# A change to a kernel

A Trainium2 kernel in raw Bass. Each change is traced through the code before it is run; then its result is given, and at the end why.

## The inputs

From the reference program:

~~~python
D_MODEL = 1024
BATCH = 1
SEQ = 512
DEPTH = 2
CHUNK = 64
HEAD_DIM = 64
NORM_EPS = 1e-6
D_RWKV = D_MODEL // 2
N_RWKV_HEADS = D_RWKV // HEAD_DIM
D_CONV = D_MODEL // 2
CONV_WIDTH = 31
LORA_DECAY = 64
LORA_ICLR = 64
LORA_GATE = 128
GN_EPS = 1e-5 * HEAD_DIM
CONV_LN_EPS = 1e-5
COLS_RWKV = 3 * D_RWKV + LORA_DECAY + LORA_ICLR + LORA_GATE
COLS_A = COLS_RWKV + 2 * D_CONV
N_FOX_HEADS = D_MODEL // HEAD_DIM
D_FOX = N_FOX_HEADS * HEAD_DIM
COLS_C = 4 * D_FOX + N_FOX_HEADS
Q_BLOCK = 128
D_FF = 2816
N_A_LAYERS = (DEPTH + 1) // 2
N_C_LAYERS = DEPTH // 2
GRID_W = 64
ROPE_THETA = 10000.0
EPS = 1e-6
MLA_HEADS = 6
MLA_NOPE = 64
MLA_ROPE = 32
MLA_V = 64
MLA_Q_RANK = 256
MLA_KV_RANK = 128
GQA_HEADS = 6
GQA_KV_HEADS = 2
GQA_DIM = 64
GMLP_GROUPS = 4
GMLP_DIM = 64
GMLP_CHUNK = 128
W_A = MLA_HEADS * MLA_V
W_B = GQA_HEADS * GQA_DIM
W_C = GMLP_GROUPS * GMLP_DIM
D_MIX = W_A + W_B + W_C
D_IN = 1568
MEM_TOKENS = 256
MEM_HEADS = 4
MEM_DIM = 128
CONV_W = 3
def setup_inputs(seed=0):
    out = dict(first_inputs(seed))
    for name, value in second_inputs(seed + 1).items():
        if name != "x":
            out[name + "_2"] = value
    return out
def setup_inputs(seed=0):
    import zlib
    import numpy as np
    out = dict(_drawn_inputs(seed))
    spreads = {}
    factors = {'a_lnx_g': 5.072,
     'c_q_norm_g': 7.198,
     'c_k_norm_g': 7.938,
     'mla_q_norm_2': 8.0,
     'gqa_q_norm_2': 8.0,
     'gqa_k_norm_2': 8.0,
     'gmlp_v_norm_2': 5.163,
     'gmlp_b_s_2': 5.412,
     'mem_x_norm_2': 8.0,
     'mem_kv_norm_2': 8.0,
     'ffn_conv_b_2': 8.0}
    for name, (base, spread) in spreads.items():
        noise = np.random.default_rng([zlib.crc32(name.encode()), seed]).standard_normal(out[name].shape)
        drawn = base * np.exp(spread * noise) if base else spread * noise
        out[name] = __import__('jax').numpy.asarray(drawn.astype(out[name].dtype))
    for name, factor in factors.items():
        out[name] = (out[name] * factor).astype(out[name].dtype)
    return out
~~~

## The kernel

This version passes the check below. Parts that the changes do not touch are left out, as marked.

~~~python
from contextlib import ExitStack
import numpy as np
import concourse.bass as bass
from concourse import mybir
ALU = mybir.AluOpType
ACT = mybir.ActivationFunctionType
AX = mybir.AxisListType
F32 = mybir.dt.float32
F32R = mybir.dt.float32r
P128 = 128
T = 512
TT = T // P128
D = 1024
DT = D // P128
FF = 2816
FT = FF // P128
HD = 64
C = 32
NCH = T // C
NH = 8
NHP = NH // 2
# ... lines 22 to 34 left out
NVEC = 0
# ... lines 36 to 38 left out
CON_SPEC = [("ident", 128), ("ones", 128), ("blk", 128), ("causal", 128), ("mlow", C), ("mup", C),
            ("mupi", C), ("mupin", C), ("reset", T), ("cosa", TT * 16), ("sina", TT * 16),
# ... lines 41 to 46 left out
ZC = 1312
# ... lines 48 to 50 left out
          ("mixb", 0), ("mem", 0), ("ffnc", 0), ("mixb", 1), ("mem", 1), ("ffnc", 1)]
GROUPS = {"ffn": ((FT, 2), (DT, 3)), "mixa": ((22, 1), (DT, 1)), "mixc": ((12, 2), (1, 1), (4, 2), (DT, 1)),
          "mixb": ((4, 3), (1, 2), (DT, 1)), "mem": ((4, 1), (DT, 1)), "ffnc": ((FT, 2), (DT, 3))}
PANELS = {k: sum(n for n, _ in g) for k, g in GROUPS.items()}
PIECES = {k: sum(n * m for n, m in g) for k, g in GROUPS.items()}
def build(nc, dram, out, phases, final=True):
    ctx = ExitStack()
    with ctx:
        def sb(name, shape, dt=F32):
            t = ctx.enter_context(nc.sbuf_tensor(name, shape, dt))
            place[name] = nc.sbuf_base - 4 * int(np.prod(shape[1:]))
            return t
        place = {}
# ... lines 64 to 71 stand in the diff
        WLO = sb("WLO", [128, 2, PIECE], F32R)
        WK = sb("WK", [128, 38, T])
        RS = sb("RS", [128, 2, T])
        VEC = sb("VEC", [128, NVEC])
        VH = sb("VH", [128, 96])
        OMU = sb("OMU", [128, 18])
        CON = sb("CON", [128, NCON])
        ST = sb("ST", [128, 3, 64])
        AS = sb("AS", [128, 4, 8])
        NRM = sb("NRM", [128, 2, TT])
        PST = sb("PST", [128, 2, TT])
        PS = ctx.enter_context(nc.psum_tensor("PS", [128, 8, 512], F32))
        H_LO, HID_LO, WK_R = as_f32r("H_LO", H, "H"), as_f32r("HID_LO", HID, "HID"), as_f32r("WK_R", WK, "WK")
        SC_R = as_f32r("SC_R", SC, "SC")
        XHI = 30
        sems = {}
        def S(name):
            if name not in sems:
                sems[name] = ctx.enter_context(nc.semaphore(name))
            return sems[name]
        def vec(name, i, n=1):
            o = VEC_OFF[name]
            return VEC[:, o + i:o + i + n] if isinstance(i, int) else VEC[:, bass.ds(i + o, n)]
        def con(name):
            return CON[:, CON_OFF[name]:CON_OFF[name] + dict(CON_SPEC)[name]]
        ident, ones, blk = con("ident"), con("ones"), con("blk")
        def flat(region, a, n):
            return region[:].rearrange("p u t -> p (u t)")[:, a * T:a * T + n]
        plan = []
        base = {"P": 0, "N": 0, "norm": 0, "post": 0, "unit": 0, "mix": 0, "hidden": 0, "pair": 0, "out": 0}
        counts = {}
        for kind, idx in phases:
            n = counts.get(kind, 0)
            counts[kind] = n + 1
            plan.append((kind, idx, n, dict(base)))
# ... lines 107 to 153 left out
        def split_hi(act, slot, half, m):
            act.wait_ge(S(f"raw_loaded{slot}"), half * 16 + 16)
            if not isinstance(m, int) or m >= 2:
                act.wait_ge(S("piece_done"), m - 1)
            nc.scalar.activation(WHI[:, slot, :], RAW[:, slot, :], ACT.Copy).then_inc(S("w_hi"), 1)
# ... lines 159 to 259 left out
        def token_piece(pe, p, s_, hi, lo, ks, cols, first, last, tiles=TT):
# ... lines 261 to 284 left out
        def norm_square(act, pos, k):
            wait_x(act, pos, k)
            if pos < len(plan):
                gain = input_gain(*plan[pos][:2])
                nc.scalar.activation(WK_R[:, XHI + k, :], X[:, k, :], ACT.Copy, scale=gain(k)).then_inc(S("norm_hi"), 1)
            nc.scalar.activation(SC[:, k, :], X[:, k, :], ACT.Square).then_inc(S("norm_squares"), 1)
# ... lines 291 to 317 left out
        def running(dve, name, at, squares, sq_at, d):
            if 0 < d < DT - 1:
# ... lines 320 to 322 left out
                nc.vector.tensor_tensor(SC[:, 0, :], SC[:, 0, :], SC[:, d, :], ALU.add).then_inc(S(name), 1)
# ... lines 324 to 330 left out
        def norm_root(act, n, P0):
            act.wait_ge(S("norm_sum"), n + 1)
            nc.scalar.activation(NRM[:, 0, :], PS[:, 4 * (1 - P0 % 2) + 3, 0:T:128], ACT.Sqrt, bias=eps[:, 0:1], scale=1.0 / D).then_inc(S("norm_root"), 1)
        def norm_tree(dve, n):
            dve.wait_ge(S("norm_squares"), DT * (n + 1))
            for i, w in enumerate((4, 2, 1)):
                if i:
                    dve.wait_ge(S("norm_tree"), 3 * late_before[n] + i)
                nc.vector.tensor_tensor(SC[:, 0:w, :], SC[:, 0:w, :], SC[:, w:2 * w, :], ALU.add).then_inc(S("norm_tree"), 1)
# ... lines 340 to 348 left out
        def norm_copy(act, n, P0):
            act.wait_ge(S("norm_spread"), n + 1)
            nc.scalar.activation(RS[:, 1, :], PS[:, 4 * (1 - P0 % 2) + 2, :], ACT.Copy).then_inc(S("norm_rs"), 1)
# ... lines 352 to 381 left out
        def out_product(pe, kind, p, hi, lo, fresh, between=None):
# ... lines 383 to 451 left out
        def post_act(act, kind, where, m, pos, gain):
            n = len(out_pieces(kind))
            for d in range(DT):
# ... lines 455 to 460 left out
                nc.scalar.activation(SC[:, d, :], bank(p.slot), ACT.Square).then_inc(S("post_squares"), 1)
                if d < DT - 1:
                    nc.scalar.activation(F[:, d, :], bank(p.slot), ACT.Copy, scale=gain(d)).then_inc(S("panel_out"), 1)
# ... lines 464 to 467 left out
            nc.scalar.activation(PST[:, 0, :], PS[:, 4 * p.slot + 1, 0:T:128], ACT.Sqrt, bias=eps[:, 0:1], scale=1.0 / D).then_inc(S("post_root"), 1)
            nc.scalar.activation(F[:, DT - 1, :], bank(p.slot), ACT.Copy, scale=gain(DT - 1)).then_inc(S("panel_out"), 1)
        def post_dve(dve, kind, where, m):
# ... lines 471 to 484 left out
            def add(k):
                dve.wait_ge(S("post_scaled"), DT * m + k + 1)
                nc.vector.tensor_tensor(X[:, k, :], X[:, k, :], F[:, k, :], ALU.add).then_inc(S("x_post"), 1)
# ... lines 488 to 513 left out
        def res_dve(dve, kind, where, after):
            for d in range(DT):
# ... lines 516 to 519 left out
                nc.vector.tensor_tensor(X[:, d, :], X[:, d, :], bank(p.slot), ALU.add).then_inc(S("panel_out"), 1)
# ... lines 521 to 523 left out
        def parts_act(act, made, at, n, hi0):
            for k in range(n):
                made(act, k)
                nc.scalar.activation(WK_R[:, hi0 + k, :], H[:, k, :], ACT.Copy).then_inc(S("mix_hi"), 1)
        def parts_dve(dve, at, n, hi0):
            for k in range(n):
                dve.wait_ge(S("mix_hi"), at + k + 1)
                nc.vector.tensor_tensor(H_LO[:, k, :], H[:, k, :], WK_R[:, hi0 + k, :].bitcast(F32), ALU.subtract).then_inc(S("mix_lo"), 1)
# ... lines 532 to 548 left out
        def ffn_act(act, n, b):
            apart = late(b["norm"])
            def one(p):
# ... lines 552 to 561 left out
                gate = SC[:, p.slot, :]
# ... lines 563 to 566 left out
                nc.scalar.activation(at_tile(WK_R, 8, p.e), at_tile(HID, 0, p.e), ACT.Copy).then_inc(S("hidden_hi"), 1)
            panels(act, group(b, "ffn", 0), one, 0, 2)
            panels(act, group(b, "ffn", 0), one, 2)
        def ffn_dve(dve, n, b):
            apart = late(b["norm"])
            def one(p):
                first, second = p.is_first(), isinstance(p.e, int) and p.e == 1
                gate, up = SC[:, p.slot, :], SC[:, 2 + p.slot, :]
# ... lines 575 to 584 left out
                nc.vector.tensor_tensor(gate, bank(p.slot), RS[:, 1, :], ALU.mult).then_inc(S("gate_scaled"), 1)
# ... lines 586 to 588 left out
                nc.vector.tensor_tensor(up, bank(p.slot, 1), RS[:, 1, :], ALU.mult).then_inc(S("panel_out"), 1)
                dve.wait_ge(S("panel_out"), p.P + 1)
                dve.wait_ge(S("silu_done"), p.e + (FT * n + 1))
                nc.vector.tensor_tensor(at_tile(HID, 0, p.e), gate, up, ALU.mult).then_inc(S("hidden_made"), 1)
                dve.wait_ge(S("hidden_hi"), p.e + (FT * b["hidden"] + 1))
                nc.vector.tensor_tensor(at_tile(HID_LO, 0, p.e), at_tile(HID, 0, p.e), at_tile(WK_R, 8, p.e).bitcast(F32),
                                        ALU.subtract).then_inc(S("hidden_lo"), 1)
            panels(dve, group(b, "ffn", 0), one, 0, 2)
            panels(dve, group(b, "ffn", 0), one, 2)
        def hidden_fresh(b):
            return "hidden_hi", "hidden_lo", FT * b["hidden"]
        def hidden_hi(k):
            return WK_R[:, 8 + k, :]
        def hidden_lo(k):
            return HID_LO[:, k, :]
# ... lines 604 to 610 stand in the diff
                   first_tiles=first_tiles, first_tokens=first_tokens, norm_copy=norm_copy, NRM=NRM, RAW=RAW, WHI=WHI, WLO=WLO,
                   h_hi=h_hi, h_lo=h_lo, h_hi_t=h_hi_t, h_lo_t=h_lo_t, ahead=ahead, split_hi=split_hi, split_lo=split_lo,
                   parts_act=parts_act, parts_dve=parts_dve, sb=sb, cones=cones, token_spread=token_spread,
                   out_panel=out_panel, out_product=out_product, memn_dram=memn_dram, kv_dram=kv_dram)
        for kind, maker in makers().items():
            if any(p[0] == kind for p in phases):
                mods[kind] = maker(env)
        def following(pos):
            if pos + 1 < len(plan):
                return pos + 1, plan[pos + 1][3]["norm"]
            return (pos + 1, NN) if final else None
        block = ctx.enter_context(nc.Block())
        @block.sync
        def _(sp):
            sp.dma_start(VEC[:], dram["vec"]).then_inc(S("vec_loaded"), 16)
            for i in range(DT // 2):
                sp.dma_start(X[:, 2 * i:2 * i + 2, :], dram["x"][:, 2 * i:2 * i + 2, :]).then_inc(S(f"x_loaded{i}"), 16)
# ... lines 628 to 630 left out
            for pos, (kind, idx, n, b) in enumerate(plan):
# ... lines 632 to 635 left out
            if final:
                for i in range(DT // 2):
                    sp.wait_ge(S("out_made"), 2 * i + 2)
                    sp.dma_start(out[:, 2 * i:2 * i + 2, :], H[:, 2 * i:2 * i + 2, :]).then_inc(S("stored"), 16)
                sp.wait_ge(S("stored"), 16 * (DT // 2))
            else:
# ... lines 642 to 644 left out
                sp.dma_start(out, X[:]).then_inc(S("stored"), 16)
                sp.wait_ge(S("stored"), 16)
        @block.gpsimd
        def _(pool):
            for i, v in enumerate((EPS, 1.0, GN_EPS, LN_EPS)):
                nc.gpsimd.memset(eps[:, i:i + 1], v).then_inc(S("eps_set"), 1)
            for pos, (kind, idx, n, b) in enumerate(plan):
# ... lines 652 to 656 left out
        def _(act):
# ... lines 658 to 662 left out
            for pos, (kind, idx, n, b) in enumerate(plan):
# ... lines 664 to 677 left out
        def _(dve):
            dve.wait_ge(S("vec_loaded"), 16)
            nc.vector.tensor_scalar(VH[:], vec("ng", 0, 96), 0.5, None, ALU.mult).then_inc(S("half_gains"), 1)
            nc.vector.tensor_scalar(OMU[:, 0:14], vec("mu", 0, 14), -1.0, 1.0, ALU.mult, ALU.add).then_inc(S("one_minus"), 1)
            nc.vector.tensor_scalar(OMU[:, 14:18], vec("k_a", 0, 4), -1.0, 1.0, ALU.mult, ALU.add).then_inc(S("one_minus"), 1)
# ... lines 683 to 737 left out
        self.P0, self.N0, self.e, self.P, self.N, self.half = P0, N0, e, P, N, half
# ... lines 739 to 755 left out
def memory_attention(env, spec):
    S, PS, AS, nc, ident = env["S"], env["PS"], env["AS"], env["nc"], env["ident"]
# ... lines 758 to 762 left out
    def pe(pe, U0, norm0, at):
        def scores(u):
            U = U0 + u
# ... lines 766 to 768 left out
        def turn(u):
            U = U0 + u
# ... lines 771 to 792 left out
    def act(act, U0):
        for u in range(N + 6):
            if 0 <= u - 3 < N:
# ... lines 796 to 799 left out
                nc.scalar.activation(PT(w % 3)[:, 0:n], PS[:, 3 + w % 2, 0:n], ACT.Copy).then_inc(S("at_copied"), 1)
            if u < N:
                U = U0 + u
# ... lines 803 to 807 left out
            if u >= 5 and (u - 5) % TT == TT - 1:
                h = (u - 5) // TT
                act.wait_ge(S("at_pv"), U0 + TT * (h + 1))
                nc.scalar.activation(spec["hi"](h), PS[:, 5 + h % 2, :], ACT.Copy).then_inc(S("mix_hi"), 1)
    def dve(dve, U0, at):
        for u in range(N + 6):
            if u < N:
                U = U0 + u
                dve.wait_ge(S("at_scores"), U + 1)
                nc.vector.reduce_max(stat(1, U), PS[:, u % 3, 0:n], AX.X, negate=True).then_inc(S("at_max"), 1)
# ... lines 818 to 828 left out
    return dict(pe=pe, act=act, dve=dve, n=N)
def pair_attention(env, spec):
    S, PS, AS, nc, ident = env["S"], env["PS"], env["AS"], env["nc"], env["ident"]
# ... lines 832 to 841 left out
    def pe(pe, U0, norm0, out0, free=None, beside=None, released=None):
        def scores(u):
            g, t, n = unit(u)
            U = U0 + u
# ... lines 846 to 854 left out
        def turn(u):
            g, t, n = unit(u)
            U = U0 + u
# ... lines 858 to 864 left out
        def pv(u):
            g, t, n = unit(u)
            U = U0 + u
# ... lines 868 to 887 left out
    def act(act, U0, out, beside=None):
        for u in range(N + 6):
            if 0 <= u - 3 < N:
# ... lines 891 to 895 left out
                nc.scalar.activation(spec["PT2"](w % 2)[:, :, 0:n], PS[:, 4:6, 0:n], ACT.Copy).then_inc(S("at_copied"), 1)
            if u < N:
                g, t, n = unit(u)
                U = U0 + u
# ... lines 900 to 910 left out
    def dve(dve, U0, late=None, beside=None, ready=None):
        for u in range(N + 7):
            if u < N:
                g, t, n = unit(u)
                U, banks = U0 + u, score_banks(u)
# ... lines 916 to 920 left out
                nc.vector.reduce_max(stat(1, U), PS[:, banks, 0:n], AX.X, negate=True).then_inc(S("at_max"), 1)
# ... lines 922 to 942 left out
    return dict(pe=pe, act=act, dve=dve, n=N)
def turning(env, name, nf, src, rows=None, banks=(7, 3)):
    S, PS, ident = env["S"], env["PS"], env["ident"]
# ... lines 946 to 954 left out
    def reader(eng, at, put):
        for f in range(nf):
            eng.wait_ge(S(name + "_turned"), at + f + 1)
            put(f, PS[0:rows(f), banks[f % 2], :]).then_inc(S(name + "_placed"), 1)
    return pe, reader
def make_ffnc(env):
    S, PS, HID, SC, H, vec, nc = (env[k] for k in ("S", "PS", "HID", "SC", "H", "vec", "nc"))
# ... lines 962 to 975 left out
    def act(act, idx, n, b):
        WK_R = env["WK_R"]
        def one(p, first=False, last=False):
# ... lines 979 to 992 left out
            nc.scalar.activation(SC[:, 4 * p.slot, :], SC[:, 4 * p.slot, :], ACT.Silu).then_inc(S("csilu_done"), 1)
# ... lines 994 to 996 left out
            nc.scalar.activation(at_tile(WK_R, 8, e), at_tile(HID, 0, e), ACT.Copy).then_inc(S("hidden_hi"), 1)
        ends_apart(act, env["group"](b, "ffnc", 0), one)
    def dve(dve, idx, n, b):
        WK_R, HID_LO = env["WK_R"], env["HID_LO"]
        def one(p, first=False, last=False):
# ... lines 1002 to 1009 left out
                scaled = nc.vector.tensor_tensor(z, bank(p.slot, part), env["RS"][:, 1, :], ALU.mult)
# ... lines 1011 to 1023 left out
            nc.vector.tensor_tensor(at_tile(HID, 0, e), SC[:, 4 * p.slot, :], SC[:, 4 * p.slot + 1, :], ALU.mult).then_inc(S("hidden_made"), 1)
# ... lines 1025 to 1030 left out
    return dict(sp=sp, pe=pe, act=act, dve=dve)
def make_mem(env):
    S, PS, WK, nc, flat = (env[k] for k in ("S", "PS", "WK", "nc", "flat"))
    bank = env["bank"]
    NHM = 4
    WK_R = env["WK_R"]
# ... lines 1037 to 1040 left out
    H_LO = env["H_LO"]
# ... lines 1042 to 1050 left out
    def pool(pool, idx, n, b):
# ... lines 1052 to 1054 left out
        pool.dma_start(flat(WK, 16, 4 * T), env["kv_dram"][idx]).then_inc(S("mem_loaded"), 16)
# ... lines 1056 to 1078 left out
            nc.vector.scalar_tensor_tensor(out=at_tile(WK, 12, p.e), in0=bank(p.slot), scalar=128 ** -0.5, in1=env["RS"][:, 1, :],
                                           op0=ALU.mult, op1=ALU.mult).then_inc(S("panel_out"), 1)
# ... lines 1081 to 1083 left out
    return dict(sp=sp, pool=pool, pe=pe, act=act, dve=dve, hi0=HI0)
def make_mixc(env):
    S, PS, SC, HID, WK, H, ST, vec, nc, flat = (env[k] for k in ("S", "PS", "SC", "HID", "WK", "H", "ST", "vec", "nc", "flat"))
# ... lines 1087 to 1090 left out
    WK_R, HID_LO, SC_R, H_LO = env["WK_R"], env["HID_LO"], env["SC_R"], env["H_LO"]
# ... lines 1092 to 1100 left out
    def products(g, t, n):
        qs = slice(128 * t, 128 * t + 128)
        both = [(2 * g + i, slice(HD * i, HD * i + HD), 32 * i + 2 * g + i) for i in range(2)]
# ... lines 1104 to 1168 left out
    def act(act, idx, n, b):
        P = b["P"]
        ahead, hi = env["ahead"], env["split_hi"]
        for i, dst in enumerate((q_tok, k_tok, v_tok)):
# ... lines 1173 to 1191 left out
            if i < 2:
# ... lines 1193 to 1195 left out
                nc.scalar.activation(tok(SC, 0), dst, ACT.Square).then_inc(S("fox_squares"), 1)
# ... lines 1197 to 1202 left out
        def placed(fs):
            for f in fs:
                act.wait_ge(S("fox_turned"), f + 1)
                o, scale = (k_hi(f), vec("ckg", 0)) if f < DT else (q_hi[:, f - DT, :], qg)
                nc.scalar.activation(o, PS[:, TURN_BANKS[f % 4], :], ACT.Copy, scale=scale).then_inc(S("fox_hi"), 1)
# ... lines 1208 to 1227 left out
    def dve(dve, idx, n, b):
# ... lines 1229 to 1235 left out
        def sums(i):
            dve.wait_ge(S("fox_squares"), i + 1)
            nc.vector.reduce_sum(SCST[:, 0, 64 * i:64 * i + 64].rearrange("p (t h) -> p t h", t=TT),
                                 tok(SC, 0).rearrange("p t (h c) -> p t h c", c=HD), AX.X).then_inc(S("fox_sums"), 1)
# ... lines 1240 to 1292 left out
    return dict(sp=sp, pe=pe, act=act, dve=dve, hi0=HI0)
def make_mixb(env):
    S, PS, SC, HID, WK, H, RS, vec, nc, flat = (env[k] for k in ("S", "PS", "SC", "HID", "WK", "H", "RS", "vec", "nc", "flat"))
    WK_R, HID_LO, H_LO = env["WK_R"], env["HID_LO"], env["H_LO"]
# ... lines 1297 to 1303 left out
    Z = t3(HID, 0, ZC)
# ... lines 1305 to 1308 left out
    U = WK[:, 10:12, :]
# ... lines 1310 to 1529 left out
    def act(act, idx, n, b):
# ... lines 1531 to 1554 left out
        for e in range(4):
# ... lines 1556 to 1569 left out
            if e == 1:
                act.wait_ge(S("panel_out"), P + 2)
                nc.scalar.activation(SQL, Z[:, :, 0:384], ACT.Square).then_inc(S("hyb_squares"), 1)
            if e == 2:
                act.wait_ge(S("panel_out"), P + 3)
                nc.scalar.activation(SQH, Z[:, :, 416:928], ACT.Square).then_inc(S("hyb_squares"), 1)
# ... lines 1576 to 1607 left out
        def beside(u):
            if u == 3:
                act.wait_ge(S("gmlp_normed"), 2 * (n + 1))
                for k in (6, 7):
                    copy(WK_R[:, HI0 + k, :], H[:, k, :]).then_inc(S("mix_hi"), 1)
# ... lines 1613 to 1618 left out
        for j in range(6):
            act.wait_ge(S("hyb_o_placed"), 6 * n + j + 1)
            copy(WK_R[:, HI0 + ORDER[2 + j], :], H[:, ORDER[2 + j], :]).then_inc(S("mix_hi"), 1)
    def dve(dve, idx, n, b):
# ... lines 1623 to 1627 left out
        def total(d, s):
            nc.vector.reduce_sum(d, s, AX.X).then_inc(S("hyb_sums"), 1)
# ... lines 1630 to 1716 left out
        def beside(u):
            if u == 1:
                dve.wait_ge(S("gmlp_spread"), n + 1)
                dve.wait_ge(S("gmlp_y"), 2 * (n + 1))
                for gp in range(2):
                    stt(out=H[:, 6 + gp, :], in0=U[:, gp, :], scalar=vec("on", DT * idx + 6 + gp), in1=PS[:, 7, :],
# ... lines 1723 to 1725 left out
            if u == 4:
                for j, k in enumerate((6, 7)):
                    dve.wait_ge(S("mix_hi"), b["mix"] + j + 1)
                    tt(H_LO[:, k, :], H[:, k, :], WK_R[:, HI0 + k, :].bitcast(F32), ALU.subtract).then_inc(S("mix_lo"), 1)
# ... lines 1730 to 1736 left out
        for j in range(7):
            if j < 6:
                k = ORDER[2 + j]
                dve.wait_ge(S("hyb_o_spread"), 2 * n + 1 + j // 3)
                stt(out=H[:, k, :], in0=H[:, k, :], scalar=vec("on", DT * idx + k), in1=PS[:, 5 if j < 3 else 1, :],
                    op0=ALU.mult, op1=ALU.mult).then_inc(S("hyb_o_placed"), 1)
            if j >= 1:
                k = ORDER[1 + j]
                dve.wait_ge(S("mix_hi"), b["mix"] + j + 2)
                tt(H_LO[:, k, :], H[:, k, :], WK_R[:, HI0 + k, :].bitcast(F32), ALU.subtract).then_inc(S("mix_lo"), 1)
    return dict(sp=sp, pool=pool, pe=pe, act=act, dve=dve, hi0=HI0, out_pe=out_pe)
def make_mixa(env):
    S, PS, SC, HID, WK, H, RS, ST, vec, nc, flat = (env[k] for k in ("S", "PS", "SC", "HID", "WK", "H", "RS", "ST", "vec", "nc", "flat"))
    eps, con, ones, blk, ident, bank, OMU = (env[k] for k in ("eps", "con", "ones", "blk", "ident", "bank", "OMU"))
    ORDER = [4, 5, 6, 7, 12, 13, 18, 14, 19, 15, 20, 21, 16, 17, 0, 1, 2, 3, 8, 9, 10, 11]
    AT = {e: i for i, e in enumerate(ORDER)}
    K0 = AT[4]
    R_, K_, V_ = HID[:, 0:4, :], HID[:, 4:8, :], HID[:, 8:12, :]
    lora_in, gate_in = HID[:, 12, :], HID[:, 13, :]
    cval, cgate = HID[:, 14:18, :], HID[:, 18:22, :]
    PAD = CONVW - 1
    glu = flat(WK, 0, 4 * (T + PAD)).rearrange("p (f t) -> p f t", f=4)
    acc, csq = WK[:, 5:9, :], WK[:, 0:4, :]
    sg, cum, A_, G_ = WK[:, 9:13, :], WK[:, 13:17, :], WK[:, 17:21, :], WK[:, 21:25, :]
    updn, gup, kkn = SC[:, 2, :], SC[:, 3, :], WK[:, 25:29, :]
    e_inv, bonus = cum, cum
    E_IN = HID[:, 14:22, :].rearrange("p (a u) t -> p a u t", a=2)
    alpha, beta, kappa, rho = sg, kkn, K_, R_
    beta_end, kappa_end = A_, SC[:, 4:8, :]
    ends = ST[:, 2, :].rearrange("p (f c) -> p f c", f=4)
    sums, recips = ST[:, 0, 0:32], ST[:, 1, 0:32]
    Vt, At, Bt, Kt = WK[:, 30:34, :], H[:, 0:4, :], WK[:, 34:38, :], H[:, 4:8, :]
# ... lines 1769 to 1775 stand in the diff
    S2 = [state4(WK, 25, 8), state4(WK, 34, 6)]
    steps = [flat(RS, 0, 256).rearrange("p (h v) -> p h v", h=NHP), RS[:, 0, 256:512].rearrange("p (h v) -> p h v", h=NHP)]
    y = WK[:, 34:38, :]
    HI0 = 25
# ... lines 1780 to 1786 stand in the diff
    kept = [WK[:, 29, :], HID[:, 20, :]]
    FILL = {}
# ... lines 1789 to 1797 stand in the diff
            FILL["e", half, k] = 4
    for k in range(3):
        for x in range(4):
            FILL["tokens", k, x] = 2
        if k == 0:
            FILL["rho",] = 6
    for c in range(1, NCH):
        FILL["state", c] = 2
    FILL["last",] = 4
    FILLED, total = {}, 0
    for at, count in FILL.items():
        FILLED[at] = (total, total + count)
        total += count
# ... lines 1811 to 1818 left out
    def hc(h, q):
        return 16 * (h % 2) + 4 * q + h // 2
# ... lines 1821 to 1823 left out
    def sp(sp, idx, n, b):
        load, group = env["load_pieces"], env["group"]
        for i, e in enumerate(ORDER):
# ... lines 1827 to 1842 left out
    def pool(pool, idx, n, b):
        pool.wait_ge(S("norm_sum"), b["norm"] + 1)
        pool.dma_start(SC[:, 2:4, :], env["dram"]["a_lora"].rearrange("p (a c) -> p a c", a=2)).then_inc(S("lora_loaded"), 16)
# ... lines 1846 to 1849 left out
        nc.gpsimd.memset(flat(HID, 16, 1024)[:, 0:1024:C + 1], 1.0).then_inc(S("pool_set"), 1)
        pool.wait_ge(S("rwkv_turned"), 4)
        pool.wait_ge(S("factors_made"), 36)
        pool.dma_start(flat(HID, 8, DT * MEM), env["memn_dram"][0]).then_inc(S("mem_loaded"), 16)
        for g in range(8):
            if g == 2:
                pool.wait_ge(S("inverse"), 1)
                pool.wait_ge(S("wy_done"), 4)
                pool.dma_start(flat(HID, 16, DT * MEM), env["memn_dram"][1]).then_inc(S("mem_loaded"), 16)
            pool.wait_ge(S("kv_copied"), g + 1)
            l, k = g // 4, g % 4
            if k < 2:
                pool.dma_start(env["kv_dram"][l, :, T * k:T * k + T], kept[g % 2]).then_inc(S(f"kv_stored{g % 2}"), 16)
            else:
                d = env["kv_dram"][l, :, 2 * T:4 * T].rearrange("p (b v) -> p b v", b=2)[:, :, 256 * (k - 2):256 * (k - 2) + 256]
                pool.dma_start(d, kept[g % 2].rearrange("p (b c) -> p b c", b=2)).then_inc(S(f"kv_stored{g % 2}"), 16)
    def pe(pe, idx, n, b):
# ... lines 1867 to 1890 left out
        def kv_unit(u):
            l, piece, k = u // 64, u // 8, u % 8
            slot, w, x = (N_out + piece) % 2, env["RAW"], memn[l]
            if u == 0:
                pe.wait_ge(S("mats_masked"), 4)
# ... lines 1896 to 1901 left out
            if u % 64 < 32:
                half = piece % 2
# ... lines 1904 to 1911 left out
        def fill(*at):
            a, e = FILLED[at]
            for u in range(a, e):
                kv_unit(u)
        def gram(kind, banks):
            l, r = ((alpha, beta), (kappa, alpha), (kappa, rho), (beta, rho))[kind]
            for par in range(2):
                rows = slice(64 * par, 64 * par + 64)
                for q in range(TT):
                    for hp in range(NHP):
                        for j in range(4):
                            ts = slice(128 * q + C * j, 128 * q + C * j + C)
                            col = C * (4 * q + hp)
                            mm = pe.matmul(PS[C * j:C * j + C, banks[par], col:col + C], l[rows, hp, ts], r[rows, hp, ts],
                                           start=True, stop=True)
                mm.then_inc(S("mats_done"), 1)
                if kind >= 2:
                    fill("gram", kind, par)
# ... lines 1930 to 1934 left out
        for i in range(22):
# ... lines 1936 to 1941 left out
            if i == K0 + 5:
                for f in range(4):
                    pe.wait_ge(S("head_squares"), f + 1)
                    head_sums(f, KKB[f], SC[:, 4:8, :], "kk_sums")
# ... lines 1946 to 1960 left out
            if i == K0 + 19:
                pe.wait_ge(S("lora_copied"), 12)
                for f in range(4):
                    pe.wait_ge(S("factors_made"), 16 + f + 1)
                    pe.matmul(PS[:, BB[f], :], blk, SC[:, 4 + f, :], start=True, stop=True).then_inc(S("kk_sums"), 1)
# ... lines 1966 to 1968 left out
        pe.wait_ge(S("mats_masked"), 2)
# ... lines 1970 to 1977 left out
        for f in range(8, 16):
            pe.wait_ge(S("rwkv_placed"), f - 1)
            turn(f, (3, 1)[f % 2])
        pe.wait_ge(S("mats_masked"), 4)
        pe.wait_ge(S("rwkv_placed"), 16)
        for x in range(4):
            if x == 3:
                pe.wait_ge(S("mats_masked"), 8)
            for h in range(NH):
                for j in range(4):
                    q, r, cols = x, slice(C * j, C * j + C), slice(64 * h, 64 * h + 64)
                    mm = pe.matmul(PS[r, NVB[q], cols], Nt[r, hc(h, q), :], Vt[r, q, cols], start=True, stop=True)
# ... lines 1990 to 2015 stand in the diff
                    for h in range(NH):
                        par = h % 2
                        for j in range(4):
                            r, cols = slice(C * j, C * j + C), slice(64 * h, 64 * h + 64)
                            o = 256 * (q % 2) + 64 * (h // 2)
                            mm = pe.matmul(PS[64 * par:64 * par + 64, banks[j], o:o + 64], l[r, q, cols], r_[r, q, cols],
                                           start=(k == 0 and q % 2 == 0 and h < 2), stop=(k == len(terms) - 1 and q % 2 == 1 and h >= NH - 2))
                if k == len(terms) - 1:
                    mm.then_inc(S("ef_done"), 1)
                fill(*(("f", half) if len(terms) == 1 else ("e", half, k)))
        pe.wait_ge(S("wy_copied"), 9)
        outer(0, FB[0], [(W, Bt)])
        pe.wait_ge(S("wy_copied"), 12)
        pe.wait_ge(S("ef_copied"), 1)
        outer(0, EB[0], [(Kt, Vt), (Bt, Z)])
        pe.wait_ge(S("ef_copied"), 5)
        outer(1, FB[1], [(W, Bt)])
        pe.wait_ge(S("ef_copied"), 9)
        outer(1, EB[1], [(Kt, Vt), (Bt, Z)])
        rounds = [0]
        def tokens(banks, l, r_, first, last):
            for x in range(4):
                if rounds[0]:
                    pe.wait_ge(S("round_done"), rounds[0])
                for q in range(TT):
                    for par in range(2):
                        for j in range(4):
                            hp = (x + j) % 4
                            h, r, o = 2 * hp + par, slice(C * j, C * j + C), 128 * q + C * j
                            mm = pe.matmul(PS[64 * par:64 * par + 64, banks[hp], o:o + C], l[r, q, 64 * h:64 * h + 64], r_[r, hc(h, q), :],
                                           start=(first and x == 0 and q == 0), stop=(last and x == 3 and q == 3))
                mm.then_inc(S("round_done"), 1)
                fill("tokens", rounds[0] // 4, x)
                rounds[0] += 1
        pe.wait_ge(S("ef_copied"), 13)
        tokens(TA, W, Qt, True, True)
        fill("rho")
# ... lines 2053 to 2055 left out
        tokens(TB, Z, Qt, False, False)
        pe.wait_ge(S("factors_made"), 40)
        for c in range(1, NCH):
            ts = slice(C * c, C * c + C)
            if c > 1:
                pe.wait_ge(S("state_ready"), c - 1)
            if c < NCH - 1:
                for par, hp in PAIRED:
                    rows = slice(64 * par, 64 * par + 64)
# ... lines 2065 to 2067 left out
            for par, hp in PAIRED:
                rows = slice(64 * par, 64 * par + 64)
# ... lines 2070 to 2072 left out
            fill("state", c)
        fill("last")
# ... lines 2075 to 2100 left out
    def act(act, idx, n, b):
        P = b["P"]
        sc = nc.scalar
        def lora(k):
# ... lines 2105 to 2107 left out
            if k < 8:
                o = sc.activation((sg, A_)[k // 4][:, f, :], src, ACT.Sigmoid, bias=vec(("dbase", "ibase")[k // 4], f))
            else:
                o = sc.activation(G_[:, f, :], src, ACT.Copy)
            o.then_inc(S("lora_copied"), 1)
        shifts = 0
        for i, e in enumerate(ORDER):
# ... lines 2115 to 2118 left out
            if K0 + 1 <= i < K0 + 5:
                f = i - K0 - 1
                act.wait_ge(S("panel_out"), P + i)
                sc.activation(SC[:, 4 + f, :], K_[:, f, :], ACT.Square, scale=vec("k_k", f)).then_inc(S("head_squares"), 1)
            if i == K0 + 5:
                act.wait_ge(S("panel_out"), P + i)
                sc.activation(lora_in[0:64, :], lora_in[0:64, :], ACT.Tanh).then_inc(S("lora_act"), 1)
            if i == K0 + 6:
                act.wait_ge(S("panel_out"), P + i)
                sc.activation(gate_in, gate_in, ACT.Sigmoid).then_inc(S("lora_act"), 1)
                act.wait_ge(S("kk_floor"), 4)
                sc.activation(sums, sums, ACT.Sqrt).then_inc(S("head_roots"), 1)
            for f in range(4):
                if i == AT[18 + f] + 1:
                    act.wait_ge(S("panel_out"), P + i)
                    sc.activation(cgate[:, f, :], cgate[:, f, :], ACT.Sigmoid).then_inc(S("cgate_made"), 1)
            if i in (AT[21] + 1, AT[21] + 2):
                act.wait_ge(S("glu_made"), 2)
                for f in (2 * (i - AT[21]) - 2, 2 * (i - AT[21]) - 1):
                    act.wait_ge(S("decay_sums"), 2 * f + 2)
                    sc.activation(e_in(f), cum[:, f, :], ACT.Exp, scale=-DECAY).then_inc(S("decays"), 1)
                    sc.activation(e_inv[:, f, :], cum[:, f, :], ACT.Exp, scale=DECAY).then_inc(S("decays"), 1)
                    sc.activation(sg[:, f, :], sg[:, f, :], ACT.Exp, scale=-DECAY).then_inc(S("decays"), 1)
            if i == AT[21] + 3:
                act.wait_ge(S("decays"), 12)
                for a in range(2):
                    sc.activation(ends[:, 2 * a:2 * a + 2, :], E_IN[:, a, 0:2, C - 1:T:C], ACT.Copy).then_inc(S("decays"), 1)
            if e < 14:
                act.wait_ge(S("proj_scaled"), shifts + 1)
                sc.activation(HID[:, e, :], SC[:, p.slot, :], ACT.Copy, scale=OMU[:, e:e + 1]).then_inc(S("shift_base"), 1)
# ... lines 2149 to 2152 left out
        def keep(*at):
            for g in groups_ended(at):
                act.wait_ge(S("kv_used"), 2 * g + 2)
                if g == 1:
                    act.wait_ge(S("inverse"), 1)
                if g >= 2:
                    act.wait_ge(S(f"kv_stored{g % 2}"), 16 * (g // 2))
                sc.activation(kept[g % 2], PS[:, KVB, :], ACT.Copy).then_inc(S("kv_copied"), 1)
        def place(f):
            act.wait_ge(S("rwkv_turned"), f + 1)
            sc.activation((Vt, At, Bt, Kt)[f // 4][:, f % 4, :], PS[:, (3, 1)[f % 2], :], ACT.Copy,
                          scale=-1.0 if f // 4 == 2 else 1.0).then_inc(S("rwkv_placed"), 1)
        for f in range(8):
            place(f)
        for kind in (2, 3):
            for par in range(2):
# ... lines 2169 to 2179 stand in the diff
                    keep("e", half, 0)
                act.wait_ge(S("ef_done"), 2 * half + k + 1)
                for j in range(4):
                    o = dst[half].rearrange("p c h v -> p c (h v)")[:, j:8:4, :]
                    sc.activation(o, PS[:, banks[half][j], :].rearrange("p (c v) -> p c v", c=2), ACT.Copy).then_inc(S("ef_copied"), 1)
                keep(*(("e", half, 1) if k else ("f", half)))
        for k in range(3):
            for x in range(4):
                keep("tokens", k, x)
            if k == 0:
                keep("rho")
        for c in range(1, NCH):
            keep("state", c)
        keep("last")
        act.wait_ge(S("y_done"), 1)
        for f in range(4):
            sc.activation(y[:, f, :], PS[:, TB[f], :], ACT.Copy).then_inc(S("y_copied"), 1)
        for f in range(4):
            act.wait_ge(S("centred"), f + 1)
            sc.activation(SC[:, 4 + f, :], y[:, f, :], ACT.Square).then_inc(S("head_squares"), 1)
        for f in range(4):
            act.wait_ge(S("gn_sums"), 4 + f + 1)
            sc.activation(sums[:, 8 * f:8 * f + 8], PS[:, TB[f], 0:T:64], ACT.Sqrt, bias=eps[:, 2:3], scale=1.0 / HD).then_inc(S("head_roots"), 1)
        for f in range(4):
            act.wait_ge(S("centred"), 4 + f + 1)
            sc.activation(csq[:, f, :], acc[:, f, :], ACT.Square).then_inc(S("head_squares"), 1)
        act.wait_ge(S("gn_sums"), 14)
        act.wait_ge(S("gn_sums"), 12)
        sc.activation(sums[:, 0:TT], PS[:, TB[1], 0:T:128], ACT.Sqrt, bias=eps[:, 3:4], scale=1.0 / 512).then_inc(S("head_roots"), 1)
        for f in range(4):
            act.wait_ge(S("ln_normed"), f + 1)
            sc.activation(H[:, 4 + f, :], acc[:, f, :], ACT.Silu, scale=vec("cln_g", f), bias=vec("cln_b", f)).then_inc(S("conv_out"), 1)
# ... lines 2212 to 2216 left out
    def dve(dve, idx, n, b):
# ... lines 2218 to 2226 left out
        def kk_floor():
            for f in range(4):
                dve.wait_ge(S("kk_sums"), f + 1)
                ve.tensor_scalar(sums[:, 8 * f:8 * f + 8], PS[:, KKB[f], 0:T:64], 1e-24, None, ALU.max).then_inc(S("kk_floor"), 1)
# ... lines 2231 to 2238 left out
        def glu_made(f):
# ... lines 2240 to 2243 left out
            tt(glu[:, f, PAD:PAD + T], cval[:, f, :], cgate[:, f, :], ALU.mult).then_inc(S("glu_made"), 1)
# ... lines 2245 to 2267 left out
        def at_ends(dst, src):
            dve.wait_ge(S("decays"), 14)
            for f in range(4):
                tt(chunks(dst, f), chunks(src, f), ends[:, f, :].unsqueeze(2).to_broadcast([128, NCH, C]), ALU.mult).then_inc(S("factors_made"), 1)
        def rk_made():
            dve.wait_ge(S("panel_out"), P + 18)
            for f in range(4):
                stt(out=SC[:, 4 + f, :], in0=R_[:, f, :], scalar=vec("r_k", f), in1=K_[:, f, :], op0=ALU.mult, op1=ALU.mult).then_inc(S("factors_made"), 1)
# ... lines 2276 to 2285 left out
        def masked(kind, banks, dst, m):
            for par in range(2):
                dve.wait_ge(S("mats_done"), 2 * kind + par + 1)
                tt(dst[:, 16 * par:16 * par + 16, :], PS[:, banks[par], :].rearrange("p (h s) -> p h s", h=16),
                   con(m).unsqueeze(1).to_broadcast([128, 16, C]), ALU.mult).then_inc(S("mats_masked"), 1)
# ... lines 2291 to 2313 left out
        for i, e in enumerate(ORDER):
# ... lines 2315 to 2319 left out
            if e < 14:
                tt(SC[:, p.slot, :], bank(p.slot), RS[:, 1, :], ALU.mult).then_inc(S("proj_scaled"), 1)
            else:
                tt(HID[:, e, :], bank(p.slot), RS[:, 1, :], ALU.mult).then_inc(S("panel_out"), 1)
# ... lines 2324 to 2335 left out
        dve.wait_ge(S("mats_masked"), 2)
# ... lines 2337 to 2343 left out
        ve.transpose(Tt.rearrange("p h t -> p t h"), Tp).then_inc(S("inverse"), 1)
# ... lines 2345 to 2374 left out
        for f in range(4):
# ... lines 2376 to 2381 left out
            tt(H[:, f, :], y[:, f, :], G_[:, f, :], ALU.mult).then_inc(S("rwkv_out"), 1)
# ... lines 2383 to 2386 left out
    return dict(sp=sp, pool=pool, pe=pe, act=act, dve=dve, hi0=HI0)
def makers():
    return dict(ffnc=make_ffnc, mem=make_mem, mixc=make_mixc, mixb=make_mixb, mixa=make_mixa)
# ... lines 2390 to 2491 left out
~~~

## The check

Each version is built for the chip and then run in the instruction-level simulator with its race detector on. The run must end, and the outputs must be finite and agree with the reference within bounds. A version can fail by a data race, a semaphore race, a deadlock, NaN or inf, wrong values, a read of memory that it has not written, or a refusal by the build. The simulator fills memory that was never written with NaN and refuses most reads of bytes that still belong to an earlier tile. The race detector takes semaphore waits and drains, with what follows from them, as order. Queue order serves between TensorE's matmuls and transposes, except in the row-tile case below; on another engine it does not order a compute instruction's write after an earlier compute instruction's read, whatever the distance. It also counts as data races, when nothing orders them, two engines on one PSUM bank and 32-partition quadrant, reads included; two matmuls from different row tiles of one tiling mode into one bank and quadrant; and two Pool instructions in which different Q7 cores both read or both write the same 16 partitions, the cores being counted from each operand's start partition. A wait on an engine's compute instruction covers its earlier compute instructions. Most reads of SBUF or PSUM bytes last written under another tensor's name are refused, padding included.

## Change 1, to the kernel above

~~~diff
--- before.py
+++ after.py
@@ -64,8 +64,9 @@
         def as_f32r(name, t, of):
             return nc.alloc_sbuf_tensor_at(name, list(t.shape), F32R, offset=place[of])
         X = sb("X", [128, DT, T])
-        H = sb("H", [128, DT, T])
-        SC = sb("SC", [128, DT, T])
+        HS = sb("HS", [128, 2 * DT, T])
+        H, SC = HS[:, 0:DT, :], HS[:, DT:2 * DT, :]
+        place["H"], place["SC"] = place["HS"], place["HS"] + 4 * DT * T
         HID = sb("HID", [128, FT, T])
         RAW = sb("RAW", [128, 2, PIECE])
         WHI = sb("WHI", [128, 2, PIECE], F32R)
@@ -604,7 +605,7 @@
         eps = sb("eps", [128, 5])
         cones = CON[:, CON_OFF["ones"]:CON_OFF["ones"] + 1].to_broadcast([128, T])
         mods = {}
-        env = dict(nc=nc, S=S, X=X, H=H, SC=SC, HID=HID, WK=WK, WK_R=WK_R, SC_R=SC_R, H_LO=H_LO, HID_LO=HID_LO, XHI=XHI, RS=RS, VEC=VEC, VH=VH, OMU=OMU,
+        env = dict(nc=nc, S=S, X=X, H=H, HS=HS, SC=SC, HID=HID, WK=WK, WK_R=WK_R, SC_R=SC_R, H_LO=H_LO, HID_LO=HID_LO, XHI=XHI, RS=RS, VEC=VEC, VH=VH, OMU=OMU,
                    CON=CON, ST=ST, AS=AS, PS=PS, vec=vec, con=con, ident=ident, ones=ones, blk=blk, flat=flat,
                    panels=panels, load_pieces=load_pieces, pe_bank=pe_bank, bank=bank, eps=eps, dram=dram, group=group,
                    feature_piece=feature_piece, token_piece=token_piece, h_fresh=h_fresh, two_tiles=two_tiles,
@@ -1769,7 +1770,8 @@
     mat = lambda r, a: flat(r, a, 1024).rearrange("p (h s) -> p h s", h=32)
     M_, Nt, Gt, Qt, Tt = mat(HID, 20), mat(HID, 18), mat(HID, 12), mat(HID, 14), mat(SC, 0)
     Mp, Tp, prod = mat(SC, 2), mat(HID, 16), RS[:, 0, :]
-    NV, Z, W = WK[:, 25:29, :], WK[:, 17:21, :], SC[:, 4:8, :]
+    NV, W, Z = SC[:, 4:8, :], WK[:, 17:21, :], WK[:, 25:29, :]
+    HS = env["HS"]
     state4 = lambda r, a, n: flat(r, a, 256 * n).rearrange("p (c h v) -> p c h v", c=n, h=NHP)
     E2 = [state4(H, 0, 8), state4(SC, 0, 8)]
     F2 = [state4(WK, 9, 8), state4(HID, 4, 8)]
@@ -1780,7 +1782,7 @@
     BA, BB = [0, 1, 3, 4], [6, 7, 5, 2]
     PAIRED = ((0, 0), (1, 1), (0, 2), (1, 3), (1, 0), (0, 1), (1, 2), (0, 3))
     KKB, LORA = [1, 2, 3, 5], [6, 7]
-    NVB, WB, ZB = [0, 1, 3, 2], [6, 7, 5, 0], [1, 3, 2, 6]
+    NVB, WZB = [0, 1, 3, 2], [6, 7, 5, 0, 1, 3, 2, 6]
     FB, EB = [[7, 5, 0, 1], [5, 0, 1, 3]], [[3, 2, 6, 7], [2, 6, 7, 5]]
     TA, TB, FS, GB, KVB = [0, 1, 3, 2], [5, 6, 7, 0], (1, 3), [1, 3, 2, 4], 4
     memn = [flat(HID, a, DT * MEM).rearrange("p (k t) -> p k t", k=DT) for a in (8, 16)]
@@ -1789,9 +1791,10 @@
     for kind in (2, 3):
         for par in range(2):
             FILL["gram", kind, par] = 4
-    for kind in "nwz":
-        for q in range(TT):
-            FILL[kind, q] = 2
+    for q in range(TT):
+        FILL["n", q] = 2
+    for q in range(TT):
+        FILL["wz", q] = 4
     for half in range(2):
         FILL["f", half] = 4
         for k in range(2):
@@ -1990,26 +1993,18 @@
             mm.then_inc(S("wy_done"), 1)
             fill("n", x)
         pe.wait_ge(S("inverse"), 1)
-        pe.wait_ge(S("mats_masked"), 8)
-        for x in range(4):
-            if x == 3:
-                pe.wait_ge(S("wy_copied"), 1)
+        pe.wait_ge(S("wy_copied"), 4)
+        for q in range(4):
+            if q == 3:
+                pe.wait_ge(S("wy_copied"), 6)
             for h in range(NH):
                 for j in range(4):
-                    q, r, cols = x, slice(C * j, C * j + C), slice(64 * h, 64 * h + 64)
-                    mm = pe.matmul(PS[r, WB[q], cols], Tt[r, hc(h, q), :], At[r, q, cols], start=True, stop=True)
-            mm.then_inc(S("wy_done"), 1)
-            fill("w", x)
-        pe.wait_ge(S("wy_copied"), 4)
-        for x in range(4):
-            if x == 3:
-                pe.wait_ge(S("wy_copied"), 5)
-            for h in range(NH):
-                for j in range(4):
-                    q, r, cols = x, slice(C * j, C * j + C), slice(64 * h, 64 * h + 64)
-                    mm = pe.matmul(PS[r, ZB[q], cols], Tt[r, hc(h, q), :], NV[r, q, cols], start=True, stop=True)
-            mm.then_inc(S("wy_done"), 1)
-            fill("z", x)
+                    r, o = slice(C * j, C * j + C), 128 * (h % 4)
+                    mm = pe.matmul(PS[r, WZB[2 * q + h // 4], o:o + 128], Tt[r, hc(h, q), :], HS[r, q:q + 13:12, 64 * h:64 * h + 64],
+                                   start=True, stop=True)
+                if h % 4 == 3:
+                    mm.then_inc(S("wy_done"), 1)
+            fill("wz", q)
         def outer(half, banks, terms):
             for k, (l, r_) in enumerate(terms):
                 for q in (2 * half, 2 * half + 1):
@@ -2169,11 +2164,16 @@
                 keep("gram", kind, par)
         for f in range(8, 16):
             place(f)
-        for k, (name, dst, banks) in enumerate((("n", NV, NVB), ("w", W, WB), ("z", Z, ZB))):
-            for q in range(TT):
-                act.wait_ge(S("wy_done"), 4 * k + q + 1)
-                sc.activation(dst[:, q, :], PS[:, banks[q], :], ACT.Copy).then_inc(S("wy_copied"), 1)
-                keep(name, q)
+        for q in range(TT):
+            act.wait_ge(S("wy_done"), q + 1)
+            sc.activation(NV[:, q, :], PS[:, NVB[q], :], ACT.Copy).then_inc(S("wy_copied"), 1)
+            keep("n", q)
+        for q in range(TT):
+            for half in range(2):
+                act.wait_ge(S("wy_done"), 5 + 2 * q + half)
+                both = WK[:, 17 + q:26 + q:8, 256 * half:256 * half + 256].rearrange("p w (h c) -> p h w c", c=64)
+                sc.activation(both, PS[:, WZB[2 * q + half], :].rearrange("p (h w c) -> p h w c", w=2, c=64), ACT.Copy).then_inc(S("wy_copied"), 1)
+            keep("wz", q)
         for half in range(2):
             for k, (dst, banks) in enumerate(((F2, FB), (E2, EB))):
                 if k == 1:
~~~

### Trace

1. Hunks in order.
 - H and SC become slices of one tensor HS [128, 16, 512]; `place["H"]` and `place["SC"]` are set by hand.
 - HS joins `env`.
 - In mixa, NV moves from WK 25:29 to SC 4:8, W from SC 4:8 to WK 17:21, Z from WK 17:21 to WK 25:29.
 - `WB` and `ZB` become the list `WZB` of eight banks.
 - FILL's "w" and "z" keys (2 each) become "wz" (4 each).
 - The PE's two rounds become one with 128-column products; `wy_done`, `wy_copied` and three waits are touched.
 - ACT's copy loop is split, and the second part writes W and Z from one bank.

2. Addresses. HS is 16 × 512 × 4 = 32768 bytes per partition, the sum of the two old tensors, so the SBUF total does not grow. `place["SC"] = place["HS"] + 4 * DT * T` adds 16384, the start of row 8. `as_f32r` needs only `t.shape` and `place[of]`, so H_LO and SC_R still alias the same bytes. `flat` does `region[:].rearrange("p u t -> p (u t)")`; rows 0:8 and 8:16 of HS are each contiguous, so the merge is valid. At and NV are now written through slices of HS and read through HS: one name.

3. The new moving operand. `HS[r, q:q+13:12, 64 * h:64 * h + 64]` at q=0 takes rows 0 and 12; at q=3 it takes 3:16:12, rows 3 and 15, inside 16. Rows 0..3 are H 0:4, which is At; rows 12..15 are SC 4:8, which is the new NV. The operand is [32, 2, 64], 128 moving columns, with dim 0 stepping one partition row and an element step of 6144. The Trainium skill's SBUF page takes partitions from dim 0 and gives 16 bits to a step; 6144 fits. The output is [32, 128] as one run; 128 elements match 2 × 64. Could the builder want equal ranks? No printed line shows such a check, so that is a residual risk and not a finding.

4. Output placement. `o = 128 * (h % 4)`, bank `WZB[2 * q + h // 4]`: h=0 at 0:128, h=3 at 384:512, h=4 starts the next bank at 0. Each output is within one 2 KiB bank. Row tile j writes partitions 32j..32j+31, so different row tiles stay in different quadrants. Each product has start and stop, so a later product's clearing of bits in that bank leaves the data, as the PSUM page states, and nothing accumulates.

5. ACT's destination. `WK[:, 17 + q:26 + q:8, ...]` at q=0 is rows 17 and 25; at q=3 it is 20:29:8, rows 20 and 28. W is 17:21 and Z is 25:29. The rearrangement "p w (h c) -> p h w c" matches the bank's "(h w c)": the first 64 columns of each 128 come from At and go to W, the second from NV and go to Z. For half=1, h=4 lands at column 256 = 64 × 4. The values agree with Tt·At and Tt·NV as before.

6. Semaphore counts. `wy_done`: four from n, then two per q, 5..12. ACT waits `5 + 2 * q + half`: 5, 6 at q=0, 9, 10 at q=2, 11, 12 at q=3. `wy_copied`: 4 from n, 8 from wz, total 12 as before. The pool's `wy_done` 4 still means that all n products are done.

7. PSUM reuse. n used banks 0, 1, 3, 2; the new round waits `wy_copied` 4, so all four are emptied. q=0 takes 6, 7; q=1 takes 5, 0; q=2 takes 1, 3; q=3 takes 2, 6. Bank 6 again needs copy 5; the PE waits for 6 at q == 3. The removed `mats_masked` 8 wait was already met at x == 3 of the n round. Bank 4 stays with the kv fills.

8. The kept waits before `outer`. `wy_copied` 9 precedes FB[0] = [7, 5, 0, 1]: bank 7 is copy 6, 5 is copy 7, 0 is copy 8, 1 is copy 9. W rows q=0,1 are copies 5..8. Then `wy_copied` 12 with `ef_copied` 1 precedes EB[0] = [3, 2, 6, 7]: copies 10, 11, 12, and bank 7 is the first F copy. FB[1] and EB[1] are covered by `ef_copied` 5 and 9 as printed.

9. Is NV in SC 4:8 too early over kappa_end? ACT runs `place(f)` through f=15 first, each waiting `rwkv_turned` f+1, so all sixteen turns have read their sources, kappa_end and beta_end included. That also frees WK 17:21 for W. Tt is SC 0:2 and Mp SC 2:4, disjoint from NV.

10. Z over beta in WK 25:29. Grams kind 0 and 3 read beta. ACT's first Z write waits `wy_done` 5, which the PE raises after all grams in its own order, and a wait covers earlier instructions. `kept[0]` is WK row 29, one past Z.

11. Does S2[0], WK 25:29, destroy Z while it is live? Z's last readers are `outer(1, ...)` and `tokens(TB, Z, Qt, False, False)`. The state loop follows on the PE, and only `c > 1` waits `state_ready`, so the first state is not made by that chain; S2 has 8 + 6 = 14 slots, matching the 14 products of c = 1..14. A first S2 write would need the PE's c=1 product, issued after the Z tokens. The DVE lines of the chain are left out, so this closes by structure and not by a printed wait.

12. E2[0] is H 0:4, over At. ACT writes it after `ef_done` 2, which follows every wz product. E2[1] is SC 0:4, over Tt, later still. NV in SC 4:8 has no later reader.

13. Fills. 16 gram + 8 n + 16 wz + 8 f + 16 e + 24 tokens + 6 rho + 30 state + 4 = 128 units, unchanged. Eight groups of 16: the second now ends at unit 32, in `fill("wz", 1)`. Could PE and ACT block each other? The PE raises `wy_done` 7, 8 before that fill; ACT copies both, then `keep("wz", 1)` releases bank 4; the PE at q=3 needs only `wy_copied` 6, which ACT reaches before that keep. ACT's `inverse` wait is already behind the PE's own. No cycle appears.

14. Weighing. Buffers, banks, counts and fills close on printed lines. The riskiest new access is Z in WK 25:29 under S2[0], closed by the PE order of `tokens(TB, Z, ...)` before the state loop, with the DVE's own waits unseen; second is the three-dimensional moving operand against a flat output. The forecast is a pass.

Verdict before the run: it passes the check (chance of passing: 81 in 100).

### Result

The version passed the check. It also gave the right result on a Trainium2 chip.

## Why change 1 passed

A near version read memory that it had not written, or went out of bounds:

~~~text
RuntimeError: Attempt to read data for sbuf tensor HS_53 (id: 27) accessed memory that's potentially conflicting with
  - H (line 60, 
~~~

From that version to this one:

~~~diff
--- before.py
+++ after.py
@@ -65,6 +65,7 @@
             return nc.alloc_sbuf_tensor_at(name, list(t.shape), F32R, offset=place[of])
         X = sb("X", [128, DT, T])
-        H = sb("H", [128, DT, T])
-        SC = sb("SC", [128, DT, T])
+        HS = sb("HS", [128, 2 * DT, T])
+        H, SC = HS[:, 0:DT, :], HS[:, DT:2 * DT, :]
+        place["H"], place["SC"] = place["HS"], place["HS"] + 4 * DT * T
         HID = sb("HID", [128, FT, T])
         RAW = sb("RAW", [128, 2, PIECE])
@@ -84,5 +85,4 @@
         H_LO, HID_LO, WK_R = as_f32r("H_LO", H, "H"), as_f32r("HID_LO", HID, "HID"), as_f32r("WK_R", WK, "WK")
         SC_R = as_f32r("SC_R", SC, "SC")
-        HS = nc.alloc_sbuf_tensor_at("HS", [128, 2 * DT, T], F32, offset=place["H"])
         XHI = 30
         sems = {}
~~~

The easiest place to break was the new moving operand, `HS[r, q:q+13:12, 64 * h:64 * h + 64]`. One access pattern reads a row of At (H rows 0 to 3) and a row of NV (SC rows 4 to 7, which are HS rows 12 to 15). The check refuses most reads of bytes last written under another tensor's name, so it is not enough that H and SC lie next to each other.

The lines that keep it right are `HS = sb("HS", [128, 2 * DT, T])` and `H, SC = HS[:, 0:DT, :], HS[:, DT:2 * DT, :]`. The copies into At and NV thereby write the tensor HS itself, and the product reads the same tensor.

The near version kept `H = sb("H", ...)` and `SC = sb("SC", ...)` and laid a second name over them with `nc.alloc_sbuf_tensor_at("HS", ..., offset=place["H"])`. Its message names a read of "sbuf tensor HS_53" that conflicts with "H (line 60": the bytes had been written under H. The message does not name the instruction; the wz product is likely, since it is the printed read of HS.

The row arithmetic holds too: q = 3 reads rows 3 and 15 of 16, and `place["SC"]` lies 16384 bytes after `place["H"]`, so SC_R still starts at SC's bytes.

The trace in hindsight. The forecast was right. Step 2 decided it: "At and NV are now written through slices of HS and read through HS: one name." Step 3 has the rows right, 0 and 12 up to 3 and 15.

Recounted: `wy_done` reaches 12, `wy_copied` 4 + 8 = 12, and the fills sum to 128.

Step 14 ranked Z under S2 and the operand's shape as riskiest; the near version failed on the name, which step 2 had closed.

Steps 9 to 11 rested partly on left-out lines, the turns' sources and the DVE's state waits; step 11 said so. The pass settles its doubt about S2 and step 3's about a [32, 2, 64] operand against a flat 128-column output, for the checker; the result reports a right chip run as well.

To carry over. When one operand is made to span two buffers, check that the last write to each of those bytes before the new read goes through the same tensor as that read; in this check most reads through an overlaid second name are refused, even at the right address, if the bytes were last written under another name.
